# A change to a kernel

A Trainium2 kernel in Tile. Each change is traced through the code before it is run; then its result is given, and at the end why.

## The inputs

From the reference program:

~~~python
D_MODEL = 1024
BATCH = 1
SEQ = 1024
DEPTH = 2
CHUNK = 64
N_EVEN = (DEPTH + 1) // 2
N_ODD = DEPTH // 2
EPS = 1e-6
S5_WIDTH = D_MODEL
S5_GROUP = 16
S5_GROUPS = S5_WIDTH // S5_GROUP
S5_STATE = 64
RET_HEADS = 8
RET_DK = D_MODEL // (2 * RET_HEADS)
RET_DV = D_MODEL // RET_HEADS
RET_QK = RET_HEADS * RET_DK
RET_WIDTH = RET_HEADS * RET_DV
ROPE_BASE = 10000.0
AB_IN = 2 * S5_WIDTH + 2 * RET_QK + 2 * RET_WIDTH
AB_MIX = S5_WIDTH + RET_WIDTH
CONV_WIDTH = D_MODEL
CONV_K = 31
C_IN = 3 * CONV_WIDTH
kernel_name = 'hybrid_s5_retention_conformer_conv'
_drawn_inputs = setup_inputs
def setup_inputs(seed: int = 0) -> dict:
    key = jax.random.key(seed)
    ks = jax.random.split(key, 24)
    f32 = jnp.float32
    nrm = lambda k, shape, s: jax.random.normal(k, shape, f32) * s
    G, N, H = S5_GROUPS, S5_STATE, S5_GROUP
    a_re = -0.5 + nrm(ks[4], (N_EVEN, G, N), 0.01)
    a_im = math.pi * jnp.arange(N, dtype=f32)[None, None, :] + nrm(ks[5], (N_EVEN, G, N), 0.01)
    log_dt = jax.random.uniform(ks[6], (N_EVEN, G), f32, math.log(1e-3), math.log(1e-1))
    return {
        'x': nrm(ks[0], (BATCH, SEQ, D_MODEL), 1.0),
        'norm_g': 1.0 + nrm(ks[1], (DEPTH, D_MODEL), 0.01),
        'final_g': 1.0 + nrm(ks[2], (D_MODEL,), 0.01),
        'w_in_ab': nrm(ks[3], (N_EVEN, D_MODEL, AB_IN), D_MODEL ** -0.5),
        's5_a_re': a_re,
        's5_a_im': a_im,
        's5_log_dt': log_dt,
        's5_b_re': nrm(ks[7], (N_EVEN, G, N, H), (2.0 * H) ** -0.5),
        's5_b_im': nrm(ks[8], (N_EVEN, G, N, H), (2.0 * H) ** -0.5),
        's5_c_re': nrm(ks[9], (N_EVEN, G, H, N), (2.0 * N) ** -0.5),
        's5_c_im': nrm(ks[10], (N_EVEN, G, H, N), (2.0 * N) ** -0.5),
        's5_d': nrm(ks[11], (N_EVEN, S5_WIDTH), 1.0),
        's5_glu_w': nrm(ks[12], (N_EVEN, S5_WIDTH, S5_WIDTH), S5_WIDTH ** -0.5),
        's5_glu_b': nrm(ks[13], (N_EVEN, S5_WIDTH), 0.01),
        'w_out_ab': nrm(ks[14], (N_EVEN, AB_MIX, D_MODEL), AB_MIX ** -0.5),
        'w_in_c': nrm(ks[15], (N_ODD, D_MODEL, C_IN), D_MODEL ** -0.5),
        'conv_w': nrm(ks[16], (N_ODD, CONV_K, CONV_WIDTH), CONV_K ** -0.5),
        'conv_b': nrm(ks[17], (N_ODD, CONV_WIDTH), 0.01),
        'conv_ln_g': 1.0 + nrm(ks[18], (N_ODD, CONV_WIDTH), 0.01),
        'conv_ln_b': nrm(ks[19], (N_ODD, CONV_WIDTH), 0.01),
        'w_out_c': nrm(ks[20], (N_ODD, CONV_WIDTH, D_MODEL), CONV_WIDTH ** -0.5),
    }
def setup_inputs(seed=0):
    import zlib
    import numpy as np
    out = dict(_drawn_inputs(seed))
    spreads = {}
    factors = {'norm_g': 5.542,
     'final_g': 30.85,
     's5_a_re': 64.0,
     's5_a_im': 50.504,
     's5_log_dt': 51.168,
     's5_b_re': 64.0,
     's5_b_im': 64.0,
     's5_c_re': 64.0,
     's5_c_im': 64.0,
     's5_glu_b': 8.0,
     'conv_b': 8.0,
     'conv_ln_g': 49.534,
     'conv_ln_b': 47.93}
    for name, (base, spread) in spreads.items():
        noise = np.random.default_rng([zlib.crc32(name.encode()), seed]).standard_normal(out[name].shape)
        drawn = base * np.exp(spread * noise) if base else spread * noise
        out[name] = __import__('jax').numpy.asarray(drawn.astype(out[name].dtype))
    for name, factor in factors.items():
        out[name] = (out[name] * factor).astype(out[name].dtype)
    return out
~~~

## The kernel

This version passes the check below. Parts that the changes do not touch are left out, as marked.

~~~python
import math
from contextlib import ExitStack, nullcontext, contextmanager
from itertools import chain, islice
import numpy as np
import concourse.bass as bass
import concourse.tile as tile
from concourse import mybir
from concourse.masks import make_identity
F32 = mybir.dt.float32
F32R = mybir.dt.float32r
I32 = mybir.dt.int32
AF = mybir.ActivationFunctionType
ALU = mybir.AluOpType
PSUM = bass.MemoryType.PSUM
DRAM = bass.MemoryType.DRAM
P = 128
D = 1024
T = 1024
KB = 8
HALF = 512
NH = 8
EPS = 1e-6
# ... lines 23 to 29 stand in the diff
G0 = 3
TP = 6
FIRST, MID, LOWS = 8, 15, 9
Y_ORDER = tuple(range(8)), (0, 2, 4, 6, 5, 7, 1, 3)
AHEAD = (0, 1, 2)
P_ORDER = ([(1, nb) for nb in range(4)] + [(2, nb) for nb in range(4)] +
           [(i, nb) for i in (6, 7) for nb in range(4)] + [(4, nb) for nb in range(4)])
V_ORDER = (1, 2, 6, 7, 3, 4, 5)
V_NG0, V_NG1, V_FG, V_GLUB, V_CB, V_LNG, V_LNB = range(7)
class Halves:
    def __init__(self, tiles):
        self.tiles = [t[:].rearrange("p (k n) -> p k n", k=KB // 2) for t in tiles]
    def __getitem__(self, i):
        p, kb, n = i
        return self.tiles[kb // (KB // 2)][p, kb % (KB // 2), n]
class Trunk:
    TAPS = (8, 7)
    def __init__(self, ctx, tc, A, out, dbg=None):
        self.ctx, self.tc, self.nc, self.A, self.out = ctx, tc, tc.nc, A, out
        self.dbg = dbg or {}
    def pool(self, name, bufs=1, space=None, stack=None, side=None):
# ... lines 51 to 55 left out
        return (stack or self.ctx).enter_context(self.tc.tile_pool(name=name, bufs=bufs, **kw))
    def bank(self, name, aux=True):
        p = self.ps_aux if aux else self.ps_mm
        return p.tile([P, HALF], F32, name=name, tag="aux" if aux else "mm")
    def vec(self, which, kb):
        return self.vecs[:, which * KB + kb: which * KB + kb + 1]
    def plan(self):
        A = self.A
        seq = [(A["w_ab"][nb], f"u{nb}") for nb in range(8)]
        seq += [(A["w_ab"][nb], f"g{nb}") for nb in range(8, 24)]
        for p in range(4):
            seq += [(A["w_ab"][28 + p], f"k{p}"), (A["w_ab"][24 + p], f"q{p}")]
            if p == 0:
                seq += [(None, f"V{i}_{j}") for i in V_ORDER for j in range(2)]
        seq += [(A["w_glu"][nb], f"glu{nb}") for nb in range(8)]
        def wo(*names):
            return [(None, n) for n in names]
        def ab(h):
            return [q for nb in range(8) for q in ((A["w_c"][8 + nb], f"cb{nb}_{h}"),
# ... lines 75 to 77 left out
        seq += wo(*(f"p{i}_{nb}" for i, nb in P_ORDER)) + wo("p5_0", "p3_0") + ab(0)
        seq += wo(*(f"p{i}_{nb}" for nb in range(1, 4) for i in (5, 3)))
        seq += cg(0, range(G0)) + ab(1) + cg(0, range(G0, 8))
        seq += cg(1, range(G0))
        seq += [(A["w_out_c"][nb], f"woc{nb}_{h}") for h in range(2) for nb in range(8)]
        self.wseq, self.wissued, self.wgot = seq, {}, 0
        self.low_load, self.early_low = {}, None
        self.ws_d, self.vs_d, self.xt_d = {}, {}, {}
        self.wnames, self.lo_d = {n for _, n in seq}, {}
    def wnext(self, name, ahead=2):
        assert self.wseq[self.wgot][1] == name, (self.wseq[self.wgot][1], name)
        for i in range(self.wgot, min(self.wgot + ahead + 1, len(self.wseq))):
            if i not in self.wissued:
                self.wissued[i] = self.wload(*self.wseq[i])
        self.wgot += 1
        return self.wissued.pop(self.wgot - 1)
    def wload(self, src, name):
# ... lines 95 to 101 left out
        tiles = None
        with (self.at(190000) if name == "cg3_0" else
# ... lines 104 to 110 left out
    def wload_again(self, src, name, low):
        nc = self.nc
        wf = self.wp.tile([P, D], F32, name=f"wf_{name}", tag="wf", bufs=3)
        wh = self.wp.tile([P, KB, P], F32R, name=f"wh_{name}", tag="wh", bufs=3)
# ... lines 115 to 126 left out
        wl = self.wp.tile([P, KB, P], F32R, name=f"wl_{name}", tag="wl", bufs=3)
# ... lines 128 to 130 left out
    def wload_f32(self, src, name):
        wf = self.wp.tile([P, D], F32, name=f"wf_{name}", tag="wf", bufs=3)
        self.nc.sync.dma_start(wf[:], src if len(src.shape) == 2 else src.rearrange("p k n -> p (k n)"))
        return wf
    def wload_split(self, wf, name, e):
        wh = self.wp.tile([P, KB, P], F32R, name=f"wh_{name}", tag="wh", bufs=3)
        wl = self.wp.tile([P, KB, P], F32R, name=f"wl_{name}", tag="wl", bufs=3)
# ... lines 138 to 142 left out
        i, nb = int(name[1]), int(name[3])
# ... lines 144 to 149 left out
    def value_sums(self, pool, k):
# ... lines 151 to 155 left out
        a11, s3, s2, s4 = (t[:] for t in a)
        for i in (7, 6, 3, 5):
            if (i, j) not in self.vs_d:
                self.vs_d[i, j] = self.dram.tile([P, D], F32, name=f"vs{i}_{j}")
        e.tensor_tensor(s3, a11, s3, op=ALU.subtract)
        e.tensor_tensor(s2, s2, s3, op=ALU.subtract)
        e.tensor_tensor(s4, s4, s2, op=ALU.subtract)
        e.tensor_tensor(a11, a11, s2, op=ALU.add)
        for i, t in ((7, s3), (6, s2), (3, s4), (5, a11)):
            self.nc.sync.dma_start(self.vs_d[i, j][:, c], t)
    def input_sums(self, pool, kb):
        nc, a = self.nc, []
        for q, tag in enumerate(("wa", "wb", "wc", "wd")):
            a.append(pool.tile([P, HALF], F32, name=f"xa{q}_{kb}", tag=tag, bufs=2))
            nc.sync.dma_start(a[q][:], self.A["xT"][kb + 4 * (q // 2), :, q % 2 * HALF:(q % 2 + 1) * HALF])
        return kb, [t[:] for t in a]
    def input_sums_made(self, kb, a):
        nc, v = self.nc, self.nc.vector
        x11, x12, x21, x22 = a
        g1, g2 = self.vec(V_NG0, kb), self.vec(V_NG0, kb + 4)
        nc.scalar.mul(x11, x11, g1)
        nc.scalar.mul(x12, x12, g1)
        v.tensor_tensor(x11, x12, x11, op=ALU.subtract)
        v.scalar_tensor_tensor(x12, x22, g2, x12, op0=ALU.mult, op1=ALU.subtract)
        v.scalar_tensor_tensor(x22, x22, g2, x11, op0=ALU.mult, op1=ALU.subtract)
        v.scalar_tensor_tensor(x21, x21, g2, x22, op0=ALU.mult, op1=ALU.subtract)
        for i, t in ((2, x22), (3, x12), (4, x21), (1, x11)):
            if i not in self.xt_d:
                self.xt_d[i] = self.dram.tile([4, P, HALF], F32, name=f"xt{i}")
            nc.sync.dma_start(self.xt_d[i][kb], t)
    def weight_low(self, pool, k, tags, bufs, e=None, cast=None):
        bufs = bufs if type(bufs) is tuple else (bufs, bufs)
        nm, nb, h = ("cb", "ca")[k % 2], k // 4, k // 2 % 2
        key, c = f"{nm}{nb}", slice(h * HALF, (h + 1) * HALF)
        src = self.A["w_c"][nb + 8 * (nm == "cb")].rearrange("p k n -> p (k n)")
        f = pool.tile([P, HALF], F32, name=f"lf_{k}", tag=tags[k % 2][0], bufs=bufs[0])
        hi = pool.tile([P, HALF], F32R, name=f"lh_{k}", tag=tags[k % 2][1], bufs=bufs[1])
        self.nc.sync.dma_start(f[:], src[:, c])
        (self.nc.gpsimd.tensor_copy if cast else self.nc.scalar.copy)(hi[:], f[:])
        (e or self.nc.vector).tensor_tensor(hi[:], f[:], hi[:].bitcast(F32), op=ALU.subtract)
        if key not in self.lo_d:
            self.lo_d[key] = self.dram.tile([P, D], F32, name=f"lo_{key}")
        self.nc.sync.dma_start(self.lo_d[key][:, c], hi[:].bitcast(F32))
    def weight_sums(self, pool, k):
        nb, c = k // 2, slice(k % 2 * HALF, (k % 2 + 1) * HALF)
# ... lines 201 to 204 left out
        a11, s3, s2, s4 = (t[:] for t in a)
        for i in (7, 6, 3, 5):
            if (i, nb) not in self.ws_d:
                self.ws_d[i, nb] = self.dram.tile([P, D], F32, name=f"ws{i}_{nb}")
        v.tensor_tensor(s3, a11, s3, op=ALU.subtract)
        v.tensor_tensor(s2, s2, s3, op=ALU.subtract)
        v.tensor_tensor(s4, s4, s2, op=ALU.subtract)
        v.tensor_tensor(a11, a11, s2, op=ALU.add)
        for i, t in ((7, s3), (6, s2), (3, s4), (5, a11)):
            self.nc.sync.dma_start(self.ws_d[i, nb][:, c], t)
    def wload_pieces(self, src, name, pieces, lo):
        nc = self.nc
        wf = self.wp.tile([P, D], F32, name=f"wf_{name}", tag="wf", bufs=3)
        wh = self.wp.tile([P, KB, P], F32R, name=f"wh_{name}", tag="wh", bufs=3)
        wl = self.wp.tile([P, KB, P], F32R, name=f"wl_{name}", tag="wl", bufs=3)
        yield wh, wl
        fl = "p k n -> p (k n)"
        for i in range(pieces):
            c = slice(i * D // pieces, (i + 1) * D // pieces)
            nc.sync.dma_start(wf[:, c], src.rearrange(fl)[:, c])
            h = wh[:].rearrange(fl)[:, c]
            nc.scalar.copy(h, wf[:, c])
            lo[i].tensor_tensor(wl[:].rearrange(fl)[:, c], wf[:, c], h.bitcast(F32), op=ALU.subtract)
            yield
    def mm3(self, ps, w, kb, x, start, stop):
        nc = self.nc
        wh, wl = w
        xh, xl = x
# ... lines 233 to 250 stand in the diff
    def run(self):
        tc, nc, A = self.tc, self.nc, self.A
        self.ps_mm = self.pool("ps_mm", 3, PSUM)
        self.cp = self.pool("cp")
        self.wp = self.pool("wp")
        self.opA = self.pool("opA", 16)
        self.dram = self.pool("dram", 1, DRAM)
# ... lines 258 to 266 left out
        nc.scalar.copy(self.warm[:], self.ones[:, 0:1])
# ... lines 268 to 271 left out
        self.gs_d = dt("gs_d", [D, T])
        self.gr_d = dt("gr_d", [D, T])
        self.yn_d = dt("yn_d", [D, T])
        self.yr_d = dt("yr_d", [D, T])
        self.x1_d = dt("x1_d", [D, T])
        self.ux_d = dt("ux_d", [D, HALF])
        with ExitStack() as mid:
            self.mid = self.pool("mid", 1, stack=mid)
            self.ps_aux = self.pool("ps_aux", 5, PSUM, stack=mid)
# ... lines 281 to 286 left out
    def layer0_front(self, st):
        tc, nc, A = self.tc, self.nc, self.A
        sp = self.pool("s5c", 1, stack=st)
        uv = self.pool("uv", 1, stack=st)
        early = ExitStack()
        ev = self.pool("ev", 1, stack=early)
        xs = [[None] * KB for _ in range(2)]
# ... lines 294 to 313 stand in the diff
                    nc.scalar.activation(acc[h][:], xt[kb][h], AF.Square)
                return
            sq = ev.tile([P, T], F32, name=f"sq_{kb}", tag="sq", bufs=2)
            nc.scalar.activation(sq[:], xt[kb][:], AF.Square)
            for h in range(2):
                c = slice(h * HALF, (h + 1) * HALF)
                nc.vector.tensor_tensor(ssum[:, c] if kb == KB - 1 else acc[h][:], acc[h][:], sq[:, c], op=ALU.add)
        idle = self.bank("idle")
        for _ in range(WARM):
            nc.tensor.matmul(idle[:, :P], self.ones[:], self.ones[:], start=True, stop=True)
        acc = [self.bank(f"ss{h}") for h in range(2)]
        def x_split(kb, h, t, g):
            xh = self.op_tile(self.opA, f"A{h}", f"xh_{kb}_{h}")
            xl = self.op_tile(self.opA, f"A{h}", f"xl_{kb}_{h}")
            cast = nc.scalar.mul(xh[:], t, g)
            split = nc.vector.scalar_tensor_tensor(xl[:], t, g, xh[:].bitcast(F32), op0=ALU.mult, op1=ALU.subtract)
# ... lines 330 to 369 stand in the diff
        rps = acc[1]
        self.token_sums([(rps, ssum[:])])
        r_mm = [self.first_stat, self.last_stat]
        self.rsqrt(self.Rtok[:], rps[:].rearrange("p (b x) -> p b x", x=64)[:, :, 0], 1.0 / D)
        for h in range(2):
            rp = acc[h]
            self.spread(rp[:], self.Rtok[:, 4 * h:4 * h + 4])
            nc.scalar.copy(self.R[:, h * HALF:(h + 1) * HALF], rp[:])
            r_mm += [self.first_spread, self.last_spread]
# ... lines 379 to 390 stand in the diff
            ut = uv.tile([P, 8, P], F32, name=f"ut_{nb}", tag="ut", bufs=2)
            def evac(h, ps):
                r = self.R[:, h * HALF:(h + 1) * HALF]
                self.u_evac[nb] = nc.vector.tensor_tensor(
                    ut[:, ::-1, h * 64:(h + 1) * 64], ps[:].rearrange("p (m j) -> p j m", j=8),
# ... lines 396 to 402 stand in the diff
        def gate_block(nb, w, dst):
            gt = uv.tile([P, T], F32, name=f"gt_{nb}", tag="ut", bufs=2)
            def evac(h, ps):
                c = slice(h * HALF, (h + 1) * HALF)
                self.gate_evac = nc.vector.tensor_tensor(gt[:, c], ps[:], self.R[:, c], op=ALU.mult)
                nc.scalar.activation(gt[:, c], gt[:, c], AF.Silu)
            scaled(nb, w, f"g{nb}", evac)
            k = nb % 8
            nc.sync.dma_start(dst[k * P:(k + 1) * P], gt[:])
        for nb in range(3):
            u_block(nb)
        with self.tc.issue_after(xdma.ins), self.tc.issue_after(r_done.ins):
            zero = ev.tile([P, P], F32, name="zero")
# ... lines 416 to 418 left out
            self.s5_params(sp, ev)
# ... lines 420 to 422 left out
        sums = self.pool("sums", 1, stack=st)
        self.s5 = self.pool("s5w", 1, stack=st)
        for nb in range(5, 8):
# ... lines 426 to 428 left out
        for nb in range(8, 24):
# ... lines 430 to 435 left out
            gate_block(nb, self.wnext(f"g{nb}"), self.gs_d if nb < 16 else self.gr_d)
# ... lines 437 to 444 left out
            with self.tc.issue_after(self.gate_evac.ins):
                if nb in (9, 11):
                    odd = self.input_sums(sums, nb - 9)
                elif nb in (10, 12):
                    self.input_sums_made(*self.input_sums(sums, nb - 9))
                elif 13 <= nb < 21:
                    self.weight_sums(sums, nb - 13)
        w, self.k0 = self.wnext("k0"), [self.bank(f"mm_k0_{h}", aux=False) for h in range(2)]
        for h in range(2):
            self.gemm(self.k0[h][:], w, xs[h])
        self.s5_out(7)
    def square_sum(self, pool, t, nb, h, key, accs):
        nc = self.nc
        tag = "sacc" if nb == 0 else "cs" if (key, nb, h) == ("s1", KB - 1, 0) else "ev"
        sq = pool.tile([P, HALF], F32, name=f"{key}q{nb}_{h}", tag=tag, bufs=4 if tag == "ev" else 1)
        nc.scalar.activation(sq[:], t[:], AF.Square)
        if nb == 0:
            accs[(key, h)] = [sq[:]]
        elif nb < KB - 1:
            a = accs[(key, h)][0]
            nc.gpsimd.tensor_tensor(a, a, sq[:], op=ALU.add)
        else:
            accs[(key, h)].append(sq[:])
# ... lines 468 to 474 left out
    def at(self, priority):
# ... lines 476 to 482 left out
    def token_sums(self, terms):
        terms = [(ps[:, b * 64:(b + 1) * 64], a[:, b * P:(b + 1) * P]) for ps, a in terms
                 for b in range(a.shape[1] // P)]
        for i, (o, a) in enumerate(terms):
            self.last_stat = self.nc.tensor.matmul(o, a, self.ones[:, :64], start=i == 0, stop=i == len(terms) - 1)
            if i == 0:
                self.first_stat = self.last_stat
# ... lines 490 to 495 left out
        nb = r4.shape[1]
# ... lines 497 to 501 left out
    def rstd(self, parts, pool, name, idle=0, banks=None):
        nc = self.nc
        n = parts[0].shape[1]
        nb = n // P
        bank = (lambda nm: banks.tile([P, HALF], F32, name=nm, tag="cn")) if banks else self.bank
        ps = bank(f"{name}_ps")
        self.token_sums([(ps, a) for a in parts])
        if idle:
            wait = self.bank(f"{name}_wait", aux=False)
# ... lines 511 to 519 left out
    def s5_params(self, sp, tp):
        nc, A = self.nc, self.A
        v = nc.vector
        n_ = [0]
        NP = 32
# ... lines 525 to 530 left out
        def ts(o, a, s1, op0, s2=None, op1=None):
# ... lines 532 to 543 left out
        are, aim, ldt = prm[:, 0, :], prm[:, 1, :], prm[:, 2, :]
# ... lines 545 to 572 left out
        live = t()
# ... lines 574 to 600 left out
        sq = t((2, NP))
# ... lines 602 to 622 left out
        def cmul(orr, oi, ar, ai, brr, bii, shape, eng=v):
            t1, t2, t3, t4 = t(shape), t(shape), t(shape), t(shape)
# ... lines 625 to 689 left out
        x2 = [tp.tile([P, 2, NP, 16], F32, name=f"s5bb{i}", tag="sq", bufs=2) for i in range(2)]
# ... lines 691 to 729 left out
    def s5_states(self, B):
# ... lines 731 to 744 left out
        V = []
# ... lines 746 to 800 left out
        ps = [self.bank(f"y{g2}_{B}") for g2 in range(2)]
# ... lines 802 to 825 left out
    def retention(self, st):
        nc, A = self.nc, self.A
# ... lines 828 to 846 left out
        for pair in range(4):
            if pair == 0:
                with ExitStack() as vst:
                    V = self.ret_values(self.pool("vp", 1, stack=vst))
# ... lines 851 to 864 left out
            ahead = pair in AHEAD and self.ret_proj(pair + 1)
# ... lines 866 to 871 left out
        nc, A, rp = self.nc, self.A, self.r0
# ... lines 873 to 907 left out
    def ret_values(self, vp):
# ... lines 909 to 929 left out
        spare = [tuple(vp.tile([P, HALF], F32R, name=f"xt{q}{kb}") for q in "hl") for kb in range(4)]
        xs = {1: self.xs[0][:4], 2: self.xs[0][4:], 3: self.xs[1][4:], 6: fetch(2, x12), 7: fetch(3, spare)}
        for n, i in enumerate(V_ORDER):
# ... lines 933 to 936 left out
            for j in range(2):
                wh, wl = (t[:].rearrange("p (k a) n -> p k (a n)", a=4) for t in self.wnext(f"V{i}_{j}"))
# ... lines 939 to 1057 left out
            on = rp.tile([P, 4, P], F32, name=f"on_{h}_{hf}", tag="on", bufs=3)
# ... lines 1059 to 1082 left out
    def split(self, src, hi, lo, eng, behind=None):
# ... lines 1084 to 1086 left out
    def layer0_back_and_layer1(self, st):
        nc, A = self.nc, self.A
# ... lines 1089 to 1091 left out
        self.ps_aux = self.pool("ps_aux1", 1, PSUM, stack=st)
# ... lines 1093 to 1095 left out
        def load_split(src, name, halves):
            res = [{}, {}]
            def put(kb, h, f):
                a, b = (self.op_tile(self.opA, f"A{h}", f"{name}{q}{kb}_{h}") for q in "hl")
# ... lines 1100 to 1106 left out
            for h in range(2):
                for n, kb in enumerate(Y_ORDER[h]):
# ... lines 1109 to 1111 left out
                    else:
                        if n % 2 == 0:
                            f2 = self.wp.tile([P, 2, HALF], F32, name=f"{name}f{kb}_{h}", tag="wf", bufs=3)
# ... lines 1115 to 1127 left out
        for nb, h in [(0, 0), (1, 0), (0, 1), (1, 1)] + [(nb, h) for nb in range(2, 6) for h in range(2)] + [(6, 0), (7, 0), (6, 1), (7, 1)]:
# ... lines 1129 to 1132 left out
            yn = lp.tile([P, HALF], F32, name=f"yn{nb}_{h}", tag="ev", bufs=4)
# ... lines 1134 to 1162 left out
            glu_end = v.scalar_tensor_tensor(t2f[nb][:], sg0.pop(nb)[:], 0.5, t3f[nb][:], op0=ALU.mult, op1=ALU.add)
        def operand(name, tag, f):
            a, b = (self.op_tile(opB if tag[0] == "B" else self.opA, tag, f"{name}{q}") for q in "hl")
# ... lines 1166 to 1170 left out
        def less(name, kb, h, tag):
            f = yr_load(f"{name}f" if h else f"{name}g", kb, h)
            v.tensor_tensor(f[:], f[:], t2f[kb][:], op=ALU.subtract)
# ... lines 1174 to 1178 left out
        def x_load(src, name, tag="ld"):
            xt = lp.tile([P, HALF], F32, name=name, tag=tag, bufs=2)
            nc.sync.dma_start(xt[:], src)
            return xt
        hx = [None, None]
        accs, kept = {}, {}
        def x1_done(i, nb, h, ps, xt, x0=None):
            t = lp.tile([P, HALF], F32, name=f"x1_{nb}_{h}", **({"tag": "xs", "bufs": 2} if i == KB - 1 else
                                                                {"tag": "ev", "bufs": 4}))
            if i == KB - 1:
                kept[h] = nb, t
            self.evac = v.tensor_tensor(t[:], ps[:], xt[:], op=ALU.add)
# ... lines 1191 to 1193 left out
            self.square_sum(lp, t, i, h, "s1", accs)
        def x_tile(nb, h, tag="ld"):
            return x_load(A["xT"][nb, :, hs(h)], f"xr{nb}_{h}", tag)
        SIDE = ("cs", "pilot", "cq", "sq")
        def side(name, nb):
            return lp.tile([P, HALF], F32, name=f"{name}{nb}", tag=SIDE[nb], bufs=1)
        def w_out_first():
            nc.scalar.activation(self.warm[:], self.ones[:, 0:1], AF.Sqrt)
            m1, u2, u3, yr0, t2, t3, t4 = {}, {}, {}, None, None, None, None
            for i, nb in P_ORDER:
                w = self.wnext(f"p{i}_{nb}")
# ... lines 1205 to 1208 left out
                if (i, nb) == (2, 1):
                    t3 = behind(self.evac, lambda kb: operand(f"t3{kb}", "B0", t3f[kb][:]))
                if (i, nb) == (6, 0):
                    t4 = behind(self.evac, lambda kb: less("yr0", kb, 0, "A0"))
                ps = self.bank(f"mm_w{i}{nb}", aux=False)
                self.gemm(ps[:], w, {1: ys0, 2: yr0, 6: t2, 7: t3, 4: t4}[i])
                if i == 1:
                    m1[nb] = side("m1", nb)
                    m1_copy = nc.scalar.copy(m1[nb][:], ps[:])
                elif i == 2:
                    x1_done(nb, nb, 0, ps, m1[nb], x_tile(nb, 0))
                elif i == 6:
                    t = u2[nb] = lp.tile([P, HALF], F32, name=f"u2_{nb}", tag="u", bufs=5)
                    self.evac = v.tensor_tensor(t[:], ps[:], m1.pop(nb)[:], op=ALU.add)
                elif i == 7:
                    t, t2x = lp.tile([P, HALF], F32, name=f"u3_{nb}", tag="u", bufs=5), u2.pop(nb)
                    self.evac = v.tensor_tensor(t[:], ps[:], t2x[:], op=ALU.add)
                    u3[nb] = side("u3x", nb)
                    gp.tensor_tensor(u3[nb][:], t[:], x_tile(nb + 4, 0, "xs")[:], op=ALU.add)
                    with self.at(100500):
                        for z, r in ((t2x, nb), (t, nb + 4)):
                            gp.tensor_tensor(z[:], z[:], x_tile(r, 1)[:], op=ALU.add)
                            nc.sync.dma_start(self.ux_d[rows(r)], z[:])
                else:
                    x1_done(nb + 4, nb + 4, 0, ps, u3.pop(nb))
                if (1, 1) <= (i, nb) <= (6, 0):
                    with self.tc.issue_after(m1_copy.ins):
                        lows(1)
                if (i, nb) == (6, 3):
# ... lines 1238 to 1247 stand in the diff
            w = self.wnext(f"p3_{nb}")
            ps = self.bank(f"mm_w3{nb}", aux=False)
            self.gemm(ps[:], w, self.yr1, hold3)
            x1_done(2 * nb + 1, nb, 1, ps, t)
        def h1(h):
            rp = self.rstd(accs[("s1", h)], lp, f"r1_{h}")
            res = []
            for kb in range(KB):
# ... lines 1256 to 1258 left out
                n = t if h else ps_cv.tile([P, HALF], F32, name=f"xn{kb}_{h}", tag="cv")
# ... lines 1260 to 1264 left out
                a, b = (self.op_tile(self.opA, f"A{h}", f"h1{q}{kb}_{h}") for q in "hl")
                g = self.vec(V_NG1, kb)
                nc.scalar.mul(a[:], n[:], g)
                v.scalar_tensor_tensor(b[:], n[:], g, a[:].bitcast(F32), op0=ALU.mult, op1=ALU.subtract)
# ... lines 1269 to 1273 left out
        def ab(h):
            for nb in range(8):
                wb = self.wnext(f"cb{nb}_{h}")
                pb = self.bank(f"mm_b{nb}_{h}", aux=False)
                with self.tc.issue_after(self.last_mm.ins) if nb == 1 else nullcontext():
                    self.gemm(pb[:], wb, hx[h])
                sg = lp.tile([P, HALF], F32, name=f"sb{nb}_{h}", tag="ev", bufs=4)
                nc.scalar.activation(sg[:], pb[:], AF.Tanh, scale=0.5)
                wa = self.wnext(f"ca{nb}_{h}")
                pa = self.bank(f"mm_a{nb}_{h}", aux=False)
                self.gemm(pa[:], wa, hx[h])
# ... lines 1285 to 1287 left out
                else:
                    nc.scalar.copy(u[:, :PADW], tail[:, nb, :])
                v.scalar_tensor_tensor(u[:, PADW:], sg[:], 1.0, pa[:], op0=ALU.add, op1=ALU.mult)
                if h == 0:
                    nc.scalar.copy(tail[:, nb, :], u[:, HALF:])
                ub[h][nb] = u
        def gates(halves, nbs, hold={}):
            for nb in nbs:
                wg = self.wnext(f"cg{nb}_{halves[0]}")
                for h in halves:
                    pg = self.bank(f"mm_g{nb}_{h}", aux=False)
                    self.gemm(pg[:], wg, hx[h], hold.get(nb) if len(halves) == 1 else None)
                    sg = lp.tile([P, HALF], F32, name=f"sgg{nb}_{h}", tag="ev", bufs=4)
# ... lines 1301 to 1306 left out
        cv = [[None] * 8 for _ in range(2)]
# ... lines 1308 to 1310 left out
        def conv(h, n2):
            accs_, outs, us, s0s = [], [], [], []
            late = h == 0 and n2 == 0
            for nb in (n2, n2 + 1):
                u = ub[h][nb]
                with self.at(105000 + 100000 * h + 100 * nb):
                    s0 = lp.tile([P, HALF], F32, name=f"tp{nb}_{h}_0", tag="tp", bufs=TP)
                    nc.scalar.activation(s0[:], u[:, 0:HALF], AF.Identity, scale=cw[:, nb, 0:1],
                                         bias=self.vec(V_CB, nb))
# ... lines 1320 to 1325 left out
                acc = ps_cv.tile([P, HALF], F32, name=f"cv{nb}_{h}", tag="cv")
                if not late:
                    with self.at(105000 + 100000 * h + 100 * nb):
                        nc.scalar.copy(acc[:], s0[:])
                accs_.append(acc)
                outs.append(opB.tile([P, HALF], F32, name=f"co{nb}_{h}", tag="B0"))
            for k in range(NT[h], CONV_K):
                for i, nb in enumerate((n2, n2 + 1)):
# ... lines 1334 to 1337 left out
                    if k == CONV_K - 1 and n2 >= 4:
                        v.tensor_tensor(accs_[i][:], accs_[i][:], pilot[h][:], op=ALU.subtract)
# ... lines 1340 to 1343 left out
            cv[h][n2:n2 + 2] = outs
        def conv_pilot(h):
            sm = lp.tile([P, HALF], F32, name=f"cs_{h}", tag="cs", bufs=1)
            gp.tensor_tensor(sm[:], cv[h][0][:], cv[h][1][:], op=ALU.add)
            gp.tensor_tensor(sm[:], sm[:], cv[h][2][:], op=ALU.add)
            sr = lp.tile([P, HALF], F32R, name=f"csr_{h}", tag="pilot", bufs=1)
            gp.tensor_tensor(sr[:], sm[:], cv[h][3][:], op=ALU.add)
# ... lines 1351 to 1355 left out
        def csquare(h, nb):
            sq = (self.opA.tile([P, HALF], F32, name=f"cvq{nb}_{h}", tag="A1") if h else
                  lp.tile([P, HALF], F32, name=f"cvq{nb}_{h}", tag="sq", bufs=1))
            nc.scalar.activation(sq[:], cv[h][nb][:], AF.Square)
            return sq
        def conv_center(h):
            acc = lp.tile([P, HALF], F32, name=f"cq_{h}", tag="cq", bufs=1)
            for nb in range(4):
                c = cv[h][nb]
                gp.tensor_tensor(c[:], c[:], pilot[h][:], op=ALU.subtract)
                if nb == 0:
                    nc.scalar.activation(acc[:], c[:], AF.Square)
                else:
                    gp.tensor_tensor(acc[:], acc[:], csquare(h, nb)[:], op=ALU.add)
            sm = lp.tile([P, HALF], F32, name=f"cs2_{h}", tag="cs", bufs=1)
            accs[("cv", h)] = sm, acc
        def conv_sums(h, n2):
            sm, acc = accs[("cv", h)]
            for nb in (n2, n2 + 1):
                if nb == 5:
                    gp.tensor_tensor(sm[:], cv[h][4][:], cv[h][5][:], op=ALU.add)
                elif nb == 6:
                    gp.tensor_tensor(sm[:], sm[:], cv[h][6][:], op=ALU.add)
                if nb < 7:
                    gp.tensor_tensor(acc[:], acc[:], csquare(h, nb)[:], op=ALU.add)
        def conv_norm(h):
            sm, acc = accs[("cv", h)]
            st = ps_cv.tile([P, HALF], F32, name=f"cst_{h}", tag="cn")
            q7 = csquare(h, 7)
            s1, s2 = st[:, 0:256], st[:, 256:512]
            if h == 0:
                gp.tensor_tensor(sm[:], sm[:], cv[h][7][:], op=ALU.add)
# ... lines 1388 to 1394 stand in the diff
            nc.scalar.activation(q4, st4[:, 0, :, 0], AF.Square, scale=1.0 / D)
            nc.scalar.mul(d4, st4[:, 0, :, 0], 1.0 / D)
            v.scalar_tensor_tensor(v4, st4[:, 1, :, 0], 1.0 / D, q4, op0=ALU.mult, op1=ALU.subtract)
            self.rsqrt(r4, v4)
            v.tensor_tensor(d4, d4, r4, op=ALU.mult)
            Rp = ps_cv.tile([P, HALF], F32, name=f"cR_{h}", tag="cn")
            self.spread(Rp[:], r4)
            Dp = ps_cv.tile([P, HALF], F32, name=f"cD_{h}", tag="cn")
            self.spread(Dp[:], d4)
            self.norm_mm[h] = self.last_stat, self.last_spread
            R = lp.tile([P, HALF], F32, name=f"RL_{h}", tag="cq", bufs=1)
            dl = lp.tile([P, HALF], F32, name=f"dl_{h}", tag="cs", bufs=1)
            for nb in range(8):
                c = cv[h][nb]
                e1, e = (v, gp) if h == 0 else (gp, gp) if nb in (3, 5, 7) else (v, v)
                z = ps_cv.tile([P, HALF], F32, name=f"zz{nb}_{h}", tag="cv") if e is v else c
                e1.tensor_tensor(z[:], c[:], (R if e1 is gp else Rp)[:], op=ALU.mult)
                if nb == 0:
                    nc.scalar.copy(R[:], Rp[:])
                    nc.scalar.copy(dl[:], Dp[:])
                e.tensor_tensor(z[:], z[:], dl[:], op=ALU.subtract)
                nc.scalar.activation(z[:], z[:], AF.Silu, scale=self.vec(V_LNG, nb), bias=self.vec(V_LNB, nb))
# ... lines 1417 to 1422 left out
                a, b = (self.op_tile(*pt, f"z{q}{nb}_{h}") for q in "hl")
# ... lines 1424 to 1427 left out
        def w_out_c(h, nb, cols, hold=None):
            w = self.wnext(f"woc{nb}_{h}")
            tag, bufs = ("tp", TP) if h and nb > 4 else ("ld", 2)
            xt = lp.tile([P, HALF], F32, name=f"x1l{nb}_{h}", tag=tag, bufs=bufs)
            with self.tc.issue_after(self.early_low.ins) if h and nb > 4 else nullcontext():
                nc.sync.dma_start(xt[:], self.x1_d[rows(nb), hs(h)])
            t = self.opA.tile([P, HALF], F32, name=f"x2_{nb}_{h}", tag=f"A{h}")
            sq = lp.tile([P, HALF], F32, name=f"s2q{nb}_{h}", tag="sacc" if nb == 0 else "ev",
                         bufs=1 if nb == 0 else 4)
            final[h].append((t, sq))
            def part(c):
                ps = self.bank(f"mm_oc{nb}_{h}_{c.start}", aux=False)
                n = c.stop - c.start
                self.gemm(ps[:, :n], w, [(a[:, c], b[:, c]) for a, b in zs[h]], hold)
                self.last_add = v.tensor_tensor(t[:, c], ps[:, :n], xt[:, c], op=ALU.add)
                nc.scalar.activation(sq[:, c], t[:, c], AF.Square)
                if 0 < nb < KB - (h == 1):
                    a = final[h][0][1]
                    gp.tensor_tensor(a[:, c], a[:, c], sq[:, c], op=ALU.add)
                nc.scalar.mul(t[:, c], t[:, c], self.vec(V_FG, nb))
            for c in cols:
                yield part(c)
        def final_norm(h, c):
# ... lines 1451 to 1455 left out
            for nb in range(8):
                if nb == 4:
                    yield
                if nb == 1 and not end:
                    nc.scalar.copy(R[:, :n], rp[:, :n])
# ... lines 1461 to 1463 left out
                if n == HALF:
                    e.tensor_tensor(t[:], t[:], (R if e is gp else rp)[:], op=ALU.mult)
                    nc.sync.dma_start(self.out[rows(nb), c0:c0 + n], t[:])
                    continue
                if nb % 2 == 0:
                    o = lp.tile([P, 2, n], F32, name=f"fo{nb}_{c0}", tag="u", bufs=5)
                e.tensor_tensor(o[:, nb % 2, :], t[:, c], (R if e is gp else rp)[:, :n], op=ALU.mult)
                if nb % 2:
                    nc.sync.dma_start(self.out[(nb - 1) * P:(nb + 1) * P, c0:c0 + n]
                                      .rearrange("(b p) t -> p b t", b=2), o[:])
        with self.at(100000):
# ... lines 1475 to 1481 stand in the diff
                w_out_rest(nb)
            h1(1)
        with self.at(300000):
            gates((0,), range(G0), {0: {5: self.last_stat}, 1: {0: self.last_stat, 3: self.last_spread}, 2: {0: self.last_spread}})
            with self.at(210000):
                ab(1)
            gates((0, 1), range(G0, 8))
            gates((1,), range(G0))
        for h in range(2):
            for n2 in range(0, 8, 2):
                if n2 == 4:
                    with self.at(150000 + h):
                        conv_pilot(h)
                with self.at(800000 + 10000 * h + 1000 * n2):
                    conv(h, n2)
                with self.at(199000 if h == 0 else 160000):
# ... lines 1498 to 1501 left out
            with self.at(199000 if h == 0 else 160000):
                conv_norm(h)
            full, quarters = [slice(0, HALF)], [slice(0, 256), slice(256, HALF)]
            def blocks(h, nbs, hold={}):
                for nb in nbs:
                    for _ in w_out_c(h, nb, full, hold.get(nb)):
                        pass
            with self.at(400000):
                if h == 0:
                    blocks(0, range(N0))
                    continue
                stat, spread = self.norm_mm[1]
                blocks(0, range(N0, 8), {N0: {HOLD: stat}, N0 + 1: {0: spread}})
            with self.at(410000):
                blocks(1, range(3))
                with self.tc.issue_after(self.last_mm.ins):
# ... lines 1518 to 1520 left out
            with self.at(430000):
# ... lines 1522 to 1525 left out
                with self.at(420000):
                    first = final_norm(1, quarters[0])
                    next(first)
                sums, spread = self.last_stat, self.last_spread
# ... lines 1530 to 1533 left out
                with self.at(425000), self.tc.issue_after(self.last_add.ins):
# ... lines 1535 to 1538 left out
def _blocks(w):
    n = w.shape[1] // P
    return np.ascontiguousarray(w.reshape(KB, P, n, P).transpose(2, 1, 0, 3))
def _shape_constants():
    f = np.float32
    c = {}
    half = 32
    freqs = (f(10000.0) ** (-np.arange(half, dtype=f) / f(half))).astype(f)
    ang = (np.arange(T, dtype=f)[None, :] * freqs[:, None]).astype(f).astype(np.float64)
    cos, sin = np.cos(ang), np.sin(ang)
    rope = np.stack([np.concatenate([cos, cos] * 2, 0), np.concatenate([sin, -sin] * 2, 0)], 1)
    c["rope_k"] = rope.astype(f)
    gam = 1.0 - 2.0 ** (-5.0 - np.arange(NH, dtype=np.float64))
    i = np.arange(P, dtype=np.float64) % 64
    c["ret_eps"] = (EPS / (0.125 * gam[None, :] ** (i + 1.0)[:, None]) ** 2).astype(f)
    jj, ii = np.meshgrid(i, i[:64], indexing="ij")
    gh = gam.reshape(4, 2).T.repeat(64, axis=0)
    c["ret_mask"] = (gh[:, :, None] ** (np.abs(ii - jj) - (ii + 1.0))[:, None, :]).astype(f)
    c["ret_kdec"] = (gam[None, :] ** (63.0 - i)[:, None]).astype(f)
    c["ret_g64"] = np.repeat((gam ** 64.0).reshape(4, 2).T, 64, axis=0).astype(f)
    m01 = np.ones((P, P), f)
    m01[:, 0] = 0.0
    c["s5_m01"] = m01
    return {k: np.ascontiguousarray(v) for k, v in c.items()}
def layout(inp):
    inp = {k: np.asarray(v) for k, v in inp.items()}
    f = np.float32
    A = {}
    A["xT"] = inp["x"][0].T.reshape(KB, P, T)
    w = inp["w_in_ab"][0]
    s5p = np.arange(D).reshape(8, 8, 16).transpose(0, 2, 1).reshape(D)
# ... lines 1570 to 1578 stand in the diff
    wo = inp["w_out_ab"][0]
    A["w_out"] = np.concatenate([_blocks(wo[:1024][s5p]), _blocks(wo[1024:])], 0)
    A["w_c"] = _blocks(inp["w_in_c"][0])
    A["w_out_c"] = _blocks(inp["w_out_c"][0])
    col = lambda v: v.reshape(KB, P).T
# ... lines 1584 to 1590 stand in the diff
    A["s5_prm"] = np.stack([gn(inp["s5_a_re"][0]), gn(inp["s5_a_im"][0]), gn(ldt)], axis=1)
    b = lambda a: a.reshape(32, 2, 64, 16).transpose(1, 2, 0, 3).reshape(P, 32, 16)
    c = lambda a: b(a.transpose(0, 2, 1))
    A["s5_br"], A["s5_bi"] = b(inp["s5_b_re"][0]), b(inp["s5_b_im"][0])
    A["s5_cr"], A["s5_ci"] = c(inp["s5_c_re"][0]), c(inp["s5_c_im"][0])
    for k in ("r", "i"):
        cc = A["s5_c" + k].reshape(2, 64, 32, 16)
        z = np.zeros((2, 64, 32, 2, 16), f)
        for g in range(2):
            z[g, :, :, g, :] = cc[g]
        A["s5_cb" + k] = z.reshape(P, 32, 32)
    dd = np.zeros((8, 8, 16, 16), f)
    dk = inp["s5_d"][0].reshape(8, 8, 16)
    for h in range(16):
        dd[:, :, h, h] = dk[:, :, h]
    A["s5_dd"] = dd.reshape(8, P, 16).transpose(1, 0, 2)
    A.update(_shape_constants())
    return {k: np.ascontiguousarray(v, dtype=f) for k, v in A.items()}
def body(tc, A, out, dbg=None):
    with ExitStack() as ctx:
        Trunk(ctx, tc, A, out, dbg).run()
def kernel(**inputs):
# ... lines 1613 to 1616 left out
    A = {k: nc.dram_tensor(k, v.shape, F32, kind="ExternalInput").ap() for k, v in arrays.items()}
    out = nc.dram_tensor("outT", (D, T), F32, kind="ExternalOutput").ap()
# ... lines 1619 to 1621 left out
    return np.ascontiguousarray(r.results[0]["outT"].T)[None]
~~~

## The check

Each version is built for the chip and then run in the instruction-level simulator with its race detector on. The run must end, and the outputs must be finite and agree with the reference within bounds. A version can fail by a data race, a semaphore race, a deadlock, NaN or inf, wrong values, a read of memory that it has not written, or a refusal by the build. The simulator fills memory that was never written with NaN and refuses most reads of bytes that still belong to an earlier tile. Tile gives a tile its slot at its first write; tiles of one tag take their slots in the order in which the code first writes them, while other ready work may be reordered; a deadlock over slots is found when the kernel is built.

## Change 1, to the kernel above

~~~diff
--- before.py
+++ after.py
@@ -23,7 +23,7 @@
 CONV_K = 31
 MAGIC = 12582912.0
 N0, HOLD = 5, 1
-WARM = 10
+WARM = 9
 IDLE = 3
 TWICE = ("wo", "cb", "ca", "cg")
 LO_V = {f"g{i}" for i in range(1, 10)} | {"u4", "u5", "u6"}
@@ -233,18 +233,18 @@
         nc.tensor.matmul(ps, wh[:, kb, :], xh, start=start, stop=False)
         nc.tensor.matmul(ps, wh[:, kb, :], xl, start=False, stop=False)
         self.last_mm = nc.tensor.matmul(ps, wl[:, kb, :], xh, start=False, stop=stop)
-    def gemm(self, ps, w, xs, hold=None):
+    def gemm(self, ps, w, xs, hold=None, ahead={}):
         seq = [(w, xs, kb) for kb in range(KB)]
-        self.gemm_seq(ps, seq, hold)
+        self.gemm_seq(ps, seq, hold, ahead)
     def after_pass(self, ins):
         if ins is not None:
             self.chained([ins], self.last_mm)
-    def gemm_seq(self, ps, seq, hold=None, ahead={}):
+    def gemm_seq(self, ps, seq, hold=None, ahead={}, begin=True):
         with ExitStack() as held:
             for i, (w, xs, kb) in enumerate(seq):
                 if hold and i in hold:
                     held.enter_context(self.tc.issue_after(hold[i].ins))
-                self.mm3(ps, w, kb, (xs[kb][0][:], xs[kb][1][:]), i == 0, i == len(seq) - 1)
+                self.mm3(ps, w, kb, (xs[kb][0][:], xs[kb][1][:]), begin and i == 0, i == len(seq) - 1)
                 self.after_pass(ahead.get(i))
     def op_tile(self, pool, tag, name):
         return pool.tile([P, HALF], F32R, name=name, tag=tag)
@@ -294,20 +294,24 @@
         self.plan()
         ssum = ev.tile([P, T], F32, name="ssum")
         self.vecs = self.cp.tile([P, 7 * KB], F32, name="vecs")
-        xv = ev.tile([P, 7 * KB + T], F32, name="xv")
-        xt = {}
-        wf = [ev.tile([P, T], F32, name=f"wf01_{i}", tag="sq", bufs=2) for i in range(2)]
-        w01 = [[self.wp.tile([P, KB, P], F32R, name=f"w{q}_u{nb}", tag=f"w{q}", bufs=3) for q in "hl"] for nb in range(2)]
-        def weights_in(a, b):
-            c = slice(a % 4 * 2 * P, (a % 4 * 2 + (b - a) * 2) * P)
-            nc.sync.dma_start(wf[a // 4][:, c], A["w01"][a // 4, :, c])
-        def weights_split(a, b):
-            for nb in range(2):
-                o = (a % 4 * 2 + nb * (b - a)) * P
-                f = wf[a // 4][:, o:o + (b - a) * P].rearrange("p (k n) -> p k n", n=P)
-                wh, wl = w01[nb]
-                nc.scalar.copy(wh[:, a:b, :], f)
-                nc.vector.tensor_tensor(wl[:, a:b, :], f, wh[:, a:b, :].bitcast(F32), op=ALU.subtract)
+        xv = ev.tile([P, 7 * KB + HALF], F32, name="xv")
+        x0b = ev.tile([P, HALF], F32, name="x0b")
+        xt = {0: (xv[:, 7 * KB:], x0b[:])}
+        JOIN = 2
+        wj = [ev.tile([P, JOIN, 3, P], F32R, name=f"w{q}_j") for q in "hl"]
+        wu = [[self.wp.tile([P, KB, P], F32R, name=f"w{q}_u{nb}", tag=f"w{q}", bufs=3) for q in "hl"] for nb in range(3)]
+        f0, f1 = (ev.tile([P, T], F32, name=f"wf01_{i}", tag="sq", bufs=2) for i in range(2))
+        f2, f3 = (self.wp.tile([P, D], F32, name=f"wf_u{i}", tag="wf", bufs=3) for i in range(2))
+        def weights_in(f, at, a, b):
+            nc.sync.dma_start(f[:, at:at + b - a], A["w012"][:, a:b])
+        def weights_split(f, hi, lo, e=nc.vector):
+            nc.scalar.copy(hi, f)
+            e.tensor_tensor(lo, f, hi.bitcast(F32), op=ALU.subtract)
+        def joint(kb):
+            weights_split(f0[:, kb * 3 * P:(kb + 1) * 3 * P].rearrange("p (b n) -> p b n", n=P),
+                          *(w[:, kb] for w in wj))
+        def single(f, nb, a, b, e=nc.vector):
+            weights_split(f.rearrange("p (k n) -> p k n", n=P), *(w[:, a:b, :] for w in wu[nb]), e)
         def squares(kb):
             if kb == 0:
                 for h in range(2):
@@ -330,40 +334,49 @@
             xs[h][kb] = (xh, xl)
             return cast, split
         nc.sync.dma_start(xv[:], A["x0v"])
-        weights_in(0, 2)
-        xt[0] = xv[:, 7 * KB:7 * KB + HALF], xv[:, 7 * KB + HALF:]
+        weights_in(f0, 0, 0, 3 * P)
+        nc.sync.dma_start(x0b[:], A["xT"][0][:, HALF:])
+        weights_in(f0, 3 * P, 3 * P, 6 * P)
         x_split(0, 0, xt[0][0], xv[:, V_NG0 * KB:V_NG0 * KB + 1])
+        joint(0)
         nc.vector.tensor_copy(self.vecs[:], xv[:, :7 * KB])
-        weights_split(0, 2)
+        x_split(0, 1, xt[0][1], self.vec(V_NG0, 0))
+        joint(1)
         for kb in range(1, KB):
             t = xt[kb] = ev.tile([P, T], F32, name=f"x_{kb}", tag="xin", bufs=7)
             xdma = nc.sync.dma_start(t[:], A["xT"][kb])
             if kb == 1:
-                weights_in(2, 4)
-            if kb == 3:
-                weights_in(4, 8)
-        x_split(0, 1, xt[0][1], self.vec(V_NG0, 0))
+                weights_in(f1, 0, 6 * P, 10 * P)
+            elif kb == 3:
+                weights_in(f2, 0, 10 * P, 18 * P)
+            elif kb == 5:
+                weights_in(f3, 0, 18 * P, 24 * P)
         for kb in range(1, KB):
             for h in range(2):
                 cast, split = x_split(kb, h, xt[kb][:, h * HALF:(h + 1) * HALF], self.vec(V_NG0, kb))
             if kb == 1:
-                weights_split(2, 4)
-            if kb == 3:
-                weights_split(4, 8)
+                for nb in range(2):
+                    single(f1[:, nb * 2 * P:(nb + 1) * 2 * P], nb, 2, 4)
+            elif kb == 3:
+                for nb in range(2):
+                    single(f2[:, nb * 4 * P:(nb + 1) * 4 * P], nb, 4, 8)
+        single(f3[:, :6 * P], 2, 2, 8, nc.gpsimd)
         with self.tc.issue_after(split.ins), self.tc.issue_after(cast.ins):
             for kb in range(KB):
                 squares(kb)
         self.xs = xs
+        for nb in range(3):
+            self.wissued[nb] = wu[nb]
         for nb in range(2):
-            self.wissued[nb] = w01[nb]
-        w2 = [self.wnext(f"u{nb}", ahead=1) for nb in range(2)]
-        u01 = [[self.bank(f"mm_u{nb}_{h}", aux=nb == 1 or h == 1) for h in range(2)] for nb in range(2)]
-        order = [(q, nb, 0, 0) for q in range(3) for nb in range(2)] + [
-            (q, nb, h, kb) for kb in range(KB) for h in range(2) for nb in range(2) for q in range(3) if h or kb]
+            self.wnext(f"u{nb}", ahead=0)
+        u012 = [[self.bank(f"mm_u{nb}_{h}", aux=nb == 1 or nb == 0 and h == 1) for h in range(2)] for nb in range(3)]
+        order = [(q, nb, 0, 0) for q in range(3) for nb in range(3)] + [
+            (q, nb, h, kb) for kb in range(KB) for h in range(2) for nb in range(3 if kb < JOIN else 2)
+            for q in range(3) if h or kb]
         for n, (q, nb, h, kb) in enumerate(order):
-            w, x = w2[nb][q == 2], xs[h][kb][q == 1]
+            w = wj[q == 2][:, kb, nb] if kb < JOIN else wu[nb][q == 2][:, kb]
             with self.tc.issue_after(self.last_mm.ins) if n else nullcontext():
-                self.last_mm = nc.tensor.matmul(u01[nb][h][:], w[:, kb, :], x[:], start=kb == 0 and q == 0,
+                self.last_mm = nc.tensor.matmul(u012[nb][h][:], w, xs[h][kb][q == 1][:], start=kb == 0 and q == 0,
                                                 stop=kb == KB - 1 and q == 2)
         self.R = self.mid.tile([P, T], F32, name="R0")
         self.Rtok = self.mid.tile([P, 8], F32, name="Rtok")
@@ -379,12 +392,15 @@
         r_done = self.last_inverse
         def scaled(nb, w, name, cb):
             for h in range(2):
+                if nb == 2:
+                    ps, rest = u012[2][h], [(w, xs[h], kb) for kb in range(JOIN, KB)]
+                    if h:
+                        self.after_pass(r_mm[0])
+                    self.gemm_seq(ps[:], rest, *([{0: r_mm[1], 4: r_mm[5]}, {3: r_mm[2]}] if h else []), begin=False)
+                    cb(h, ps)
+                    continue
                 ps = self.bank(f"mm_{name}_{h}", aux=False)
-                if nb == 2 and h:
-                    self.after_pass(r_mm[0])
-                    self.gemm_seq(ps[:], [(w, xs[h], kb) for kb in range(KB)], {0: r_mm[1], 4: r_mm[5]}, {3: r_mm[2]})
-                else:
-                    self.gemm(ps[:], w, xs[h])
+                self.gemm(ps[:], w, xs[h])
                 cb(h, ps)
         self.u_evac = {}
         def u_block(nb):
@@ -396,7 +412,7 @@
                     r.rearrange("p (m j) -> p j m", j=8), op=ALU.mult)
             if nb < 2:
                 for h in range(2):
-                    evac(h, u01[nb][h])
+                    evac(h, u012[nb][h])
             else:
                 scaled(nb, self.wnext(f"u{nb}"), f"u{nb}", evac)
             nc.sync.dma_start(self.u_d[nb].rearrange("j h g m -> (h g) j m"), ut[:])
@@ -1238,10 +1254,10 @@
                     self.t1 = behind(self.evac, lambda kb: less("yr1", kb, 1, "A1"))
                 if (i, nb) == (7, 3):
                     self.yr1 = behind(self.evac, lambda kb: operand(f"yr1{kb}", "B1", yr_load("yr1g", kb, 1)[:]))
-        def w_out_rest(nb, hold=None, hold3=None):
+        def w_out_rest(nb, hold=None, hold3=None, ahead={}):
             w = self.wnext(f"p5_{nb}")
             ps = self.bank(f"mm_w5{nb}", aux=False)
-            self.gemm(ps[:], w, self.t1, hold)
+            self.gemm(ps[:], w, self.t1, hold, ahead)
             x1_done(2 * nb, nb + 4, 1, ps, x_load(self.ux_d[rows(nb + 4)], f"uxl{nb + 4}"))
             t = lp.tile([P, HALF], F32, name=f"u4_{nb}", tag="dg", bufs=1)
             v.tensor_tensor(t[:], ps[:], x_load(self.ux_d[rows(nb)], f"uxl{nb}")[:], op=ALU.add)
@@ -1388,7 +1404,7 @@
                 gp.tensor_tensor(acc[:], acc[:], q7[:], op=ALU.add)
                 self.token_sums([(s1, sm[:]), (s2, acc[:])])
             else:
-                self.token_sums([(s1, sm[:]), (s2, acc[:]), (s1, cv[h][7][:]), (s2, q7[:])])
+                self.token_sums([(s1, sm[:]), (s1, cv[h][7][:]), (s2, acc[:]), (s2, q7[:])])
             st4 = st[:].rearrange("p (k b x) -> p k b x", k=2, x=64)
             t4 = [lp.tile([P, 4], F32, name=f"cn4_{i}_{h}", tag=f"cn4_{i}", bufs=1) for i in range(4)]
             d4, q4, v4, r4 = (t[:] for t in t4)
@@ -1475,7 +1491,7 @@
             w_out_first()
             h1(0)
         with self.at(200000):
-            w_out_rest(0, {4: self.last_stat, 6: self.last_spread}, {0: self.last_spread})
+            w_out_rest(0, {4: self.last_stat, 6: self.last_spread}, {0: self.last_spread}, {3: self.first_stat})
             with self.at(110000):
                 ab(0)
             for nb in range(1, 4):
@@ -1570,9 +1586,9 @@
     order = np.concatenate([w[:, 0:1024][:, s5p], w[:, 1024:2048][:, s5p], w[:, 4096:5120], w[:, 2048:3072]],
                            axis=1)
     A["w_ab"] = _blocks(order)
-    w01 = A["w_ab"][:2].transpose(1, 0, 2, 3)
-    part = lambda a, b: w01[:, :, a:b].reshape(P, -1)
-    A["w01"] = np.stack([np.concatenate([part(0, 2), part(2, 4)], 1), part(4, 8)])
+    part = lambda b, c, d, e: A["w_ab"][b:c, :, d:e].transpose(1, 0, 2, 3).reshape(P, -1)
+    A["w012"] = np.concatenate([part(0, 3, 0, 1), part(0, 3, 1, 2), part(0, 2, 2, 4), part(0, 2, 4, 8),
+                                part(2, 3, 2, 8)], axis=1)
     wv = w[:, 3072:4096].reshape(4, 2, P, 2, HALF)
     A["w_v"] = wv.transpose(3, 0, 2, 1, 4).reshape(8, P, KB, P)
     A["w_glu"] = _blocks(inp["s5_glu_w"][0][s5p][:, s5p])
@@ -1584,7 +1600,7 @@
     A["vecs"] = np.concatenate([col(inp["norm_g"][0]), col(inp["norm_g"][1]), col(inp["final_g"]),
                                 col(inp["s5_glu_b"][0][s5p]), col(inp["conv_b"][0]), col(inp["conv_ln_g"][0]),
                                 col(inp["conv_ln_b"][0])], axis=1)
-    A["x0v"] = np.concatenate([A.pop("vecs"), A["xT"][0]], 1)
+    A["x0v"] = np.concatenate([A.pop("vecs"), A["xT"][0][:, :HALF]], 1)
     A["conv_w"] = inp["conv_w"][0].reshape(CONV_K, KB, P).transpose(2, 1, 0)
     gn = lambda a: a.reshape(32, 2, 64).transpose(1, 2, 0).reshape(P, 32)
     ldt = np.broadcast_to(inp["s5_log_dt"][0][:, None], (64, 64))
~~~

### Trace

1. The hunks in order.
 - `WARM` goes 10 to 9: one fewer idle matmul into bank "idle" (aux).
 - `gemm` gains `ahead`; `gemm_seq` gains `begin`, which gates the start flag.
 - Front loads: `xv` shrinks to 56+512 columns, `x0b` [P,512] is new, `wj` is two [P,2,3,P] F32R tiles, `wu` covers three blocks (tags wh, wl, bufs 3), f0 and f1 use tag "sq" (bufs 2), f2 and f3 use tag "wf" (bufs 3).
 - Splits and DMAs are reordered; input `w012` replaces `w01`.
 - Matmul order: three blocks for kb<2, two for the rest, banks `u012`.
 - `scaled` for nb==2 continues in `u012[2][h]` with begin=False.
 - `w_out_rest` gains `ahead`; `conv_norm` token_sums terms are reordered; `layout` builds `w012` and a shorter `x0v`.

2. Layout of `w012`. `part(b,c,d,e)` takes [b:c, P, d:e, P], transposes to (P, block, k, n) and flattens. Widths: part(0,3,0,1)=3P, part(0,3,1,2)=3P, part(0,2,2,4)=4P, part(0,2,4,8)=8P, part(2,3,2,8)=6P. Starts are 0, 3P, 6P, 10P, 18P, end 24P. The loads use 0..3P, 3P..6P, 6P..10P, 10P..18P, 18P..24P. They match. `weights_in(f0,3P,3P,6P)` writes f0[:,384:768], inside 1024. f1 gets 512 columns, f2 1024, f3 768. All fit.

3. Splits. `joint(kb)` reads f0[kb*384:(kb+1)*384] as (b n), b=3, into `wj[.][:,kb]` of shape [P,3,P]: shapes agree. For kb==1, `single(f1[:, nb*256:(nb+1)*256], nb, 2, 4)` reads 2 blocks of k, matching the (block, k, n) order. For kb==3, f2[nb*512...] goes to k 4..8, four blocks: right. `single(f3[:,:768],2,2,8,gpsimd)`: six k blocks to `wu[2][:,2:8]`. The GpSimd subtract has SBUF operands only. `*(w[:, a:b, :] for w in wu[nb]), e` places e third after hi and lo: f, hi, lo, e. The default `e=nc.vector` is bound in the def, where nc exists.

4. Unwritten parts: `wu[nb][:,0:2,:]` is never written for any of the three blocks. Does anything read it? In the order loop kb<JOIN uses `wj`, so wu[0] and wu[1] are read at kb 2..7, and wu[2] is read by `rest` with kb in range(2,8). `mm3` indexes `wh[:, kb, :]`. No read of slices 0..1. Closed.

5. x0: `A["x0v"]` is vecs (56) plus the first 512 columns, 568 wide, and `xv` is 56+512. `x0b` comes from `A["xT"][0][:, HALF:]`. `xt[0]` is a pair of 512-wide APs; the h loop in `squares` for kb==0 uses `xt[kb][h]`, an AP, legal. `x_split(0,1,xt[0][1], self.vec(V_NG0,0))` follows the `vecs` copy. Closed.

6. Tag slots. wh and wl have bufs 3, and wu takes three each. The old code took two, then the wload of u2 with ahead=1 took the third. Now `wissued[0..2]` are set, `wnext("u0",ahead=0)` and `wnext("u1",ahead=0)` look only at index 0 and 1, and both are present. Then `wnext("u2")` with ahead 2 finds 2, issues 3 and 4. The load of u3 takes the slot of u0, freed after its last matmul. First writes in order: wu[0] at kb==1, wu[1], wu[0]/[1] later, wu[2] last. Tag wf: f2, f3, then later loads; three slots. u3's wf is third, u4's takes f2's slot, read by the split of kb==3. No cycle appears.

7. Could tag "sq" deadlock? f0, f1 take both slots; the sq tiles from `squares(1)` wait for f0's last reader, `joint(1)`, and f1's readers at kb==1. `squares` waits on the last split and cast by issue_after, which precede nothing circular. `single(f3...)` puts a scalar copy before the squares in code; `cast` and `split` remain those of kb=7 h=1. Closed.

8. PSUM banks. The mm pool has 3 and aux has 5. `u012`: nb0 h0 is mm, h1 aux; nb1 both aux; nb2 both mm (nb==1 false, nb==0 false). So mm holds u0_0, u2_0, u2_1: three of three. Aux holds idle, ss0, ss1, u0_1, u1_0, u1_1: six allocations on five slots. The old code had mm u0_0 and aux u0_1, u1_0, u1_1, also idle, ss0, ss1: the same six in aux, the sixth reusing idle's bank after the warm matmuls. Slots are assigned at first write: idle first, then u banks by matmul and acc by activation. `acc` is written after the splits. Idle has no later reader, so its release follows its last matmul. Aux closes.

9. mm continuation: does any new mm bank get requested while u2 is held? `evac` for nb 0 frees u0_0 after R is ready. `scaled(2)` requests none. u3 takes the freed u0_0 bank. Statistics use acc, aux. The u2 rest with h=0 needs no R; h=1 has holds r_mm[1], r_mm[5] and `after_pass(r_mm[0])`, as before but on i index over 6 kb: {0, 4}, ahead {3}, all below 6. Does r_mm chain depend on mm? acc[1] is token_sums and acc[h] spread, no mm bank. Indices r_mm: [first_stat,last_stat,first_spread0,last_spread0,first_spread1,last_spread1]; 5 exists.

10. Ordering inside the r_mm chain: `after_pass(r_mm[0])` puts first_stat behind last_mm, which is u2_0's last matmul. hold {0: last_stat}: u2_1's first rest matmul waits. ahead {3: first_spread0} puts it after pass 3; hold {4: last_spread1}. The first spread needs the rsqrt, not pass 4. No cycle: passes 0..3 precede the spread, pass 4 follows. Since `self.last_mm` at `after_pass(r_mm[0])` is from the h=0 gemm, the edge is forward. The h=0 rest matmuls need evac of none. Matmul start state: start=True at kb==0,q==0 on u2_h in its own bank, then no start; accumulate. stop was never set in the first section for nb=2 because kb==7 is not met there; the rest sets it at its last term. The Trainium skill's PSUM page says bits persist until the next `first_mm` in that bank, and no other group uses these banks. Closed.

11. Order list: first nine entries (q, nb,0,0) for q in 3, nb in 3; the rest skip h=0,kb=0. For h=1,kb=0 q=0 gives start. Each (nb,h) sums kb<2 for nb=2 and all kb for 0,1. `w` is [P,P]: `wj[..][:,kb,nb]`. The products q=0 wh·xh, q=1 wh·xl, q=2 wl·xh agree with `mm3`.

12. Is the GpSimd subtract on f3 rounding? The output is F32R as in other lo splits on VectorE; `lo[i]` in `wload_pieces` likewise is an engine argument. Numerically identical.

13. SBUF growth: xv loses 2048 bytes, x0b adds 2048, wj adds 2 × 768 × 4 = 6144 bytes per partition in `ev`. ev is closed by `early`, whose total hides behind left-out lines (s5_params tiles). The other pools' totals cannot be formed. f2, f3 replace wf slots that exist at bufs 3. The peak is unknown but with ev and sp, uv, opA and cp, it is a 6 KiB growth.

14. `w_out_rest(0, ..., {3: self.first_stat})`: at this point first_stat is from h1(0)'s rstd, or from its last token_sums. Hold is {4: last_stat, 6: last_spread}. `chained([first_stat], last_mm)` puts the stat after pass 3 of p5_0, and last_stat before pass 4. Does pass 0..3 depend on the stat? `self.t1` is built behind `evac` of w_out_first at (7,·), before; bank mm_w5 waits for w_out_first's evacuations. rstd's inputs, the accs sums, come from x1_done h=0, earlier. hx is not used by p5_0. No cycle; p5_0's wload is independent of h1(0). Closed.

15. conv_norm order: s1 sm, s1 cv7, s2 acc, s2 q7. start is i==0 only over the flattened terms, and each column's first write finds a cleared bit. s1's bits cleared at i=0 of the bank, so s2 first writes overwrite. Same sums, same start and stop positions. Closed.

16. Weighing: the riskiest new access is the split accumulation of `u012[2][h]`, closed by `begin and i == 0` and by its own banks. What stays open is the 6 KiB in `ev`. Nothing found breaks order, values or slots; the forecast is a pass.

Verdict before the run: it passes the check (chance of passing: 80 in 100).

### Result

The version passed the check. It also gave the right result on a Trainium2 chip.

## Why change 1 passed

A near version deadlocked:

~~~text
DeadlockException: Deadlock detected!
Tile wf_u6_790 (needed by I-793, InstDMACopy from kernel.py::224) is waiting for a slot of tag 'wf' of pool 'wp' (bufs=3); all of that tag's slots are held by wf_u3_409, wf_u4_415, wf_u5_730.
Tile wh_u3_410 (needed by I-413, InstTensorCopy from kernel.py::226) is waiting for a slot of tag 'wh' of pool 'wp' (bufs=3); all of that tag's slots are held by wh_u0_112, wh_u1_114, wh_u2_116.
Tile mm_u2_1_269 (needed by I-285, InstMatmult from kernel.py::379) is waiting for a slot of tag 'aux' of pool 'ps_aux' (bufs=5); all of that tag's slots are held by mm_u0_1_265, mm_u1_0_266, mm_u1_1_267, ss0_132, ss1_133.
[cut]
~~~

From that version to this one:

~~~diff
--- before.py
+++ after.py
@@ -370,5 +370,5 @@
         for nb in range(2):
             self.wnext(f"u{nb}", ahead=0)
-        u012 = [[self.bank(f"mm_u{nb}_{h}", aux=nb == 1 or h == 1) for h in range(2)] for nb in range(3)]
+        u012 = [[self.bank(f"mm_u{nb}_{h}", aux=nb == 1 or nb == 0 and h == 1) for h in range(2)] for nb in range(3)]
         order = [(q, nb, 0, 0) for q in range(3) for nb in range(3)] + [
             (q, nb, h, kb) for kb in range(KB) for h in range(2) for nb in range(3 if kb < JOIN else 2)
~~~

The tightest place is the PSUM slot count while `u012` is open. `ps_mm` has 3 slots and `ps_aux` has 5. With `aux=nb == 1 or nb == 0 and h == 1`, the mm tag takes u0_0, u2_0 and u2_1, exactly three. The aux tag takes idle, ss0, ss1, u1_0, u0_1 and u1_1, and the sixth reuses idle's slot once the `WARM` matmuls end.

The near version's `aux=nb == 1 or h == 1` sent u2_1 to aux as a seventh tile. The message shows `mm_u2_1_269` waiting while the five slots are held by u0_1, u1_0, u1_1, ss0 and ss1. None can be freed first. By its line number, the blocked I-285 is a matmul of the `order` loop, u2_1's first there. `issue_after` chains every later matmul of that loop behind it, so u0_1, u1_0 and u1_1 cannot finish their sums. The u banks leave through `evac`, which also needs `self.R`, and R is copied from the spreads written into ss0 and ss1. Those two are held as well: `self.after_pass(r_mm[0])` places the first statistic behind u2_0's last matmul, which follows the loop's blocked kb == 1 matmuls into u2_0, and `{3: r_mm[2]}` places the first spread behind pass 3 of u2_1's remaining matmuls. The lines `wf_u6_790` and `wh_u3_410` are likely downstream: u3's weights wait for u0's to be released, and u0's later matmuls are chained behind u2_1's first by `issue_after`.

The deciding rule is slot release, from the code and the message. The build found the deadlock, so that version never reached a chip. In the passing version u2_1 has the third mm slot, so the chain runs on; u3's first bank waits for an mm slot that `evac` frees, and nothing in u2's chain waits for u3.

The trace in hindsight. The forecast was right. Step 8 decided it, by counting three mm tiles on three slots and six aux tiles on five; steps 9 and 10 added that u2_1's passes 0 to 3 precede the spread. They did not say that a seventh aux tile would be fatal, because the `order` chain and the edges on the statistics put every release behind u2_1's first matmul.

Step 8 is false in "idle first, then u banks by matmul and acc by activation": `squares(kb)` stands before the `order` loop, so the code's first writes are idle, ss0, ss1, u1_0, u0_1, u1_1. Step 14 is false in placing `self.t1` at (7,·): the code builds it at `(i, nb) == (6, 3)`, and it is `self.yr1` that is built at (7, 3). Both come before `w_out_rest`, so its conclusion stands.

Step 13 rested on totals hidden in left-out lines; the pass settles that the 6144 added bytes fit. Steps 10 and 14 used `chained`, whose lines are not printed; the pass settles that no cycle arises there.

To carry over. When accumulators are opened earlier and held across a statistics chain, count the live tiles of each PSUM tag, and check whether any slot's release depends on passes of the very tile that waits for it.
